# A change to a kernel

A Trainium2 kernel in raw Bass. Each change is traced through the code before it is run; then its result is given, and at the end why.

## The inputs

From the reference program:

~~~python
D_MODEL = 1024
BATCH = 1
SEQ = 256
DEPTH = 1
GRID_W = 64
CTX_LEN = 256
N_MOD = 6
EPS = 1e-6
F_GROUPS = 8
F_GROUP_DIM = 128
F_WIDTH = F_GROUPS * F_GROUP_DIM
D_INNER = 2 * D_MODEL
HEAD_DIM = 64
N_HEADS = D_INNER // HEAD_DIM
N_GROUPS = 4
HEADS_PER_GROUP = N_HEADS // N_GROUPS
D_STATE = 128
BC_WIDTH = N_GROUPS * D_STATE
CONV_K = 5
CHUNK = 128
N_EXPERTS = 32
TOP_K = 4
D_FF = D_MODEL
SWIGLU_LIMIT = 7.0
SWIGLU_ALPHA = 1.702
MOE_BLOCK = 128
OFF_X = 0
OFF_BF = OFF_X + D_INNER
OFF_BB = OFF_BF + BC_WIDTH
OFF_DT = OFF_BB + BC_WIDTH
OFF_CF = OFF_DT + 2 * N_HEADS
OFF_CB = OFF_CF + BC_WIDTH
OFF_Z = OFF_CB + BC_WIDTH
OFF_F = OFF_Z + D_INNER
OFF_GF = OFF_F + F_WIDTH
OFF_GS = OFF_GF + D_MODEL
IN_COLS = OFF_GS + D_MODEL
XB_CH = OFF_DT
CONV_CH = XB_CH + 2 * BC_WIDTH
DEPTH_2 = 2
GROUP = D_MODEL // N_GROUPS
CHUNK_2 = 64
HGRN_HEADS = 4
GLA_HEADS = 4
GLA_KEY = GROUP // (2 * GLA_HEADS)
GLA_GATE_RANK = 16
GLA_GATE_NORM = 16.0
RWKV_HEADS = 4
RWKV_DECAY_RANK = 64
def setup_inputs(seed=0):
    out = dict(first_inputs(seed))
    for name, value in second_inputs(seed + 1).items():
        if name != "x":
            out[name + "_2"] = value
    return out
def setup_inputs(seed=0):
    import zlib
    import numpy as np
    out = dict(_drawn_inputs(seed))
    spreads = {}
    factors = {'ctx': 2.69,
     'c_ctx': 2.869,
     'conv_b': 4.05,
     'ssd_norm_w': 2.67,
     'b_router': 3.187,
     'b_gate_up': 8.0,
     'b_down': 6.454,
     'ln1_g_2': 2.701,
     'ln2_g_2': 3.417,
     'ln2_b_2': 3.505,
     'hgrn_lb_logits_2': 5.695,
     'hgrn_norm_g_2': 22.452,
     'gla_gate_b_2': 7.056,
     'gla_norm_g_2': 23.291,
     'rwkv_w2_2': 7.322,
     'rwkv_a0_2': 6.337,
     'rwkv_k_k_2': 26.453,
     'rwkv_k_a_2': 7.441,
     'rwkv_r_k_2': 5.085,
     'rwkv_lnx_g_2': 22.822,
     'rwkv_lnx_b_2': 31.46,
     'rwkv_v0_2': 8.0,
     'rwkv_v1_2': 3.509,
     'rwkv_v2_2': 3.426}
    for name, (base, spread) in spreads.items():
        noise = np.random.default_rng([zlib.crc32(name.encode()), seed]).standard_normal(out[name].shape)
        drawn = base * np.exp(spread * noise) if base else spread * noise
        out[name] = jnp.asarray(drawn.astype(out[name].dtype))
    for name, factor in factors.items():
        out[name] = (out[name] * factor).astype(out[name].dtype)
    return out
~~~

## The kernel

This version passes the check below. Parts that the changes do not touch are left out, as marked.

~~~python
from contextlib import ExitStack
import numpy as np
import concourse.bass as bass
from concourse import mybir
F32 = mybir.dt.float32
F32R = mybir.dt.float32r
I32 = mybir.dt.int32
ALU = mybir.AluOpType
ACT = mybir.ActivationFunctionType
AX = mybir.AxisListType
class Tok:
    def __init__(self, q, t=0.0):
# ... lines 13 to 36 left out
        self.items, self.taken, self.plain, self.pieces, self.after = items, taken, plain, pieces, after
# ... lines 38 to 40 left out
class Queue:
# ... lines 42 to 69 left out
    def count(self):
        n = 0
        for _, _, t, _ in self.all(self.items):
            if t is not None and t.need:
                n += 1
                t.val = n
    def need(self):
        for _, after, _, _ in self.all(self.items):
# ... lines 78 to 123 left out
        self.ap, self.off, self.busy = ap, off, []
# ... lines 125 to 130 left out
        b.busy = flat(toks)
# ... lines 132 to 142 left out
class Prog:
    def __init__(self, nc, ctx):
        self.nc, self.ctx = nc, ctx
        self.pe, self.dve, self.act, self.pool, self.sp = (
            Queue(n, self.sem("q_" + n)) for n in ("pe", "dve", "act", "pool", "sp"))
# ... lines 148 to 168 left out
    def split(self, src, hi, lo, q_hi, q_lo, *after):
        a = self.fn(hi, src, ACT.Copy, *after) if q_hi is self.act else self.cp(q_hi, hi, src, *after)
# ... lines 171 to 175 left out
    def ts(self, q, out, a, s1, s2, op0, op1, *after):
        if op1 is None:
            return q.do(lambda e: e.tensor_scalar(out, a, s1, None, op0), *after, cost=guess(q, size(out)))
        return q.do(lambda e: e.tensor_scalar(out, a, s1, s2, op0, op1), *after, cost=guess(q, size(out)))
# ... lines 180 to 182 left out
    def cp(self, q, out, in_, *after):
        return q.do(lambda e: e.tensor_copy(out, in_), *after, cost=guess(q, size(out)))
# ... lines 185 to 188 left out
    def run(self, block):
# ... lines 190 to 192 left out
        for q in qs:
            q.count()
# ... lines 195 to 208 left out
    def __init__(self, P, M, q, width=2048):
        self.P, self.M, self.q, self.width, self.turn, self.sems = P, M, q, width, [], {}
    def grow(self, offs, after=()):
# ... lines 212 to 258 left out
class Mem:
    K, SM, X1, G2 = 0, 2304, 3072, 5120
    HT, BT, XT, CX, BK, CB, GT = 6144, 10240, 14336, 18432, 22528, 24576, 26624
    HS, EM, CU, RING = 30720, 38912, 41984, 43008
# ... lines 263 to 290 left out
def phase_a(P, I, M, ring, early, upto=99):
    pe, dve, act, pool, sp = P.pe, P.dve, P.act, P.pool, P.sp
# ... lines 293 to 301 left out
    half = Ring(P, M, sp, 1024)
    half.grow([M.RING + 1024 * i for i in range(4)])
# ... lines 304 to 306 left out
    def cols(w, k, a, b, ring=half):
# ... lines 308 to 311 left out
        todo.append((lambda k=k, lo=lo: cols(w_in, k, lo, lo + 256), pool))
# ... lines 313 to 315 left out
    for w, n in ((wf, 8), (wsd, 16), (wo, 8)):
        todo += [(lambda w=w, c=c: half.load(lambda ap: [(ap, w[:, c, :])], [128, 1024]), dve) for c in range(n)]
# ... lines 318 to 387 left out
    t_sn = P.cp(dve, at(M.X1 + 1024 + 192, 24), pcw[:, 192:216], t)
    t_bm = P.cp(dve, at(sm + 672, 56), pcw[:, 216:272], t)
# ... lines 390 to 394 left out
    def mod_sum(n, ws):
        b, m = pmod[n % 2], mods[n % 2]
        pm = lambda j: b.ap[32 * j:32 * j + 32, 0:256]
        for h, w in enumerate(ws):
# ... lines 399 to 401 left out
        m.busy = b.busy = [P.fn(m.ap, b.ap[:, 0:256], ACT.Copy, t, m.busy)]
# ... lines 403 to 407 left out
        m.busy = [t]
# ... lines 409 to 413 left out
        b.busy = t_mod[i] = [k]
# ... lines 415 to 418 left out
    def turn_x(c, s):
        pb = bank(c % 4)
        for b in (2 * s, 2 * s + 1):
            t = P.tr(pb[:, 128 * b:128 * b + 128], xr[:, b, 128 * c:128 * c + 128], ident, g_k, t_xn[b], t_ht[c - 4] if c >= 4 else None)
        if s:
            t_ht[c] = P.fn(HT[:, c, :], pb, ACT.Copy, t)
# ... lines 425 to 439 left out
        N, ts = 512 if i < 12 else 256, []
# ... lines 441 to 467 left out
    for n, i in enumerate(order):
# ... lines 469 to 476 left out
        if n == 1:
# ... lines 478 to 484 left out
            t_cw = P.cp(dve, at(M.X1 + 1024, 192), pcw[:, 0:192], t)
# ... lines 486 to 503 left out
    def dts():
# ... lines 505 to 507 left out
        t_dsk = P.cp(dve, dsk, prow.ap[:, 128:160], t, t_ab)
        prow.busy = [t_dsk]
# ... lines 510 to 524 left out
    def sums(b):
# ... lines 526 to 535 left out
        for o, terms in todo:
            for n, (m, blk, s) in enumerate(terms):
                t = P.mm(pc[:, o:o + 32], m, da[:, blk, s], n == 0, n == len(terms) - 1, t_da, b.busy)
        t_ex = P.fn(ex, pc[:, 0:384], ACT.Exp, t, scale=-1.0)
        t_acs = P.cp(dve, at(M.X1 + 896, 128), pc[:, 0:128], t, t_ex)
        b.busy = [t_acs]
# ... lines 542 to 587 left out
        s.busy = [t]
        dst = XC[:, :, 128 * n:128 * n + 128] if n < 16 else BC[:, :, 128 * (n - 16):128 * (n - 16) + 128]
        b.busy = [P.fn(dst, b.ap.rearrange("p (q f) -> p q f", f=128), ACT.Copy, t)]
# ... lines 591 to 593 left out
    for i in range(16):
# ... lines 595 to 612 left out
        if i in (3, 4):
            o = slice(4 * i - 12, 4 * i - 8)
            t_hx.append(P.cp(pool, HX.lo[:, o, :], HF[i - 3].lo[:, :, 0:256], t_hf, t_dtm))
# ... lines 616 to 650 left out
        b.busy = [r]
# ... lines 652 to 714 left out
    def fft_tokens(g):
# ... lines 716 to 718 left out
        f.t = b.busy = [P.cp(dve, f.ap, b.ap, t, f.busy)]
# ... lines 720 to 723 left out
        f.busy = [t]
        t_uft[g] = P.fn(UFT[:, g, :], b.ap[:, 0:256], ACT.Copy, t, t_next)
        b.busy = [t_uft[g]]
# ... lines 727 to 731 left out
    E = [Buf(at(M.EM + 512 * i, 512)) for i in range(4)]
    xdt = [Buf(at(M.EM + 2048 + 512 * i, 512)) for i in range(2)]
    for q in E + xdt:
        q.busy = [s_.busy for s_ in sils] + [a_.busy for a_ in accs]
    off = [Buf(at(M.X1 + 1496, 512)), Buf(at(sm + 256, 512))]
    off[0].busy, off[1].busy = list(t_mod.values()), [t_dt, t_ab, t_dsk, t_w2] + list(t_mod.values())
    py, po = ssd[0], ssd[1]
# ... lines 739 to 745 left out
    def unit_start(u, d):
# ... lines 747 to 749 left out
        for hh in range(2):
            b, e = pa_[hh], E[2 * d + hh]
# ... lines 752 to 765 left out
        po.busy, u.off[d] = [k], k
        x = XC[:, c, 512 * g:512 * g + 512]
        u.x[d] = P.tt(pool, heads(xdt[d].ap), heads(x), wide(dt[:, c, h0:h0 + 8], 8), ALU.mult, t_xc, t_dt, xdt[d].busy)
        for hh in range(2):
            e = E[2 * d + hh]
# ... lines 771 to 773 left out
    def unit_diag(u, hh):
        g, c = u.g, u.c
        for h in range(4):
            o = slice(64 * (4 * hh + h), 64 * (4 * hh + h) + 64)
            for d in range(2):
                t = P.mm(py.ap[:, o], E[2 * d + hh].ap[:, 128 * h:128 * h + 128], xdt[d].ap[:, o], d == 0, d == 1,
                         u.m[d][hh], u.x[d], py.busy)
        for d in range(2):
            E[2 * d + hh].busy = [t]
# ... lines 783 to 810 left out
        b.busy = [k]
# ... lines 812 to 818 left out
    for n, (kind, lo, i) in enumerate(plan):
# ... lines 820 to 855 left out
    def widen(v, banks, *after):
        for i in range(2):
            b = banks[i]
            for c in range(4):
                o = 8 * v + 4 * i + c
                t = P.mm(b.ap[:, 128 * c:128 * c + 128], mx[:, o:o + 1].to_broadcast([128, 128]), ident, True, True, b.busy, list(t_mod.values()), t_w2)
            b.busy = [P.fn(vec[v][:, 512 * i:512 * i + 512], b.ap, ACT.Copy, t, after)]
            t_vec[v].append(b.busy[0])
    t_scan = [t_sq["last"], [q.busy for q in E + xdt + cu]]
# ... lines 865 to 876 left out
        b.busy = [P.fn(cst, b.ap[:, 0:32], ACT.Copy, t, t_main)]
# ... lines 878 to 882 left out
    def product(src, K, banks, after, then=None, last=1):
        out = [None] * 4
        for c in range(0, K - last + 1):
            ws = [next_piece() for _ in range(last if c == K - last else 1)]
            for b in range(2):
                for i, w in enumerate(ws):
                    for h in range(2):
                        n = 2 * b + h
                        out[n] = P.mm3(banks[n].ap, src(c + i, b), w.at(slice(None), slice(512 * h, 512 * h + 512)), c + i == 0,
                                       c + i == K - 1, w.tok, banks[n].busy, after(c + i))
# ... lines 893 to 900 left out
        q.busy = b.busy
    for q, b in zip(hi4, pa_ + fb):
        q.busy = b.busy
# ... lines 904 to 925 left out
        q.busy = [P.tt(dve, T1[:, b, 512 * h:512 * h + 512], q.ap, G[:, b, 512 * h:512 * h + 512], ALU.mult, tf[n],
                       t_g[2 * h], t_g[2 * h + 1], t_scan)]
# ... lines 928 to 941 left out
            router_parts(lo4[0])
        if c in (3, 8):
            early()
    ts_ = product(v_parts, 16, hi4, lambda c: t_vf[c % 4 // 2, c // 4], fill, last=2)
    widen(0, lo4[0:2])
    ring.grow([M.HS + 2048 * i for i in range(4)], ts_)
    t_mix = []
    for b in range(2):
        for h in range(2):
            q, n = hi4[2 * b + h], 2 * b + h
            o = MIX[:, b, 512 * h:512 * h + 512]
            k = P.stt(o, q.ap, inv2[:, b:b + 1], G[:, b, 1024 + 512 * h:1536 + 512 * h], ALU.mult, ALU.mult, ts_[n], t_inv2,
                      t_g[4 + 2 * h], t_g[5 + 2 * h])
            q.busy = [k]
            t_mix.append(P.tt(pool if h else dve, o, o, T1[:, b, 512 * h:512 * h + 512], ALU.add, k, t_t1[n]))
    ring.grow([M.GT, M.GT + 2048], t_mix)
    MT = Split(M.at12(M.CX, 8, 256), M.at12(M.BT, 8, 256))
    t_mt2 = []
    t = {}
    for b in range(2):
        for c in range(8):
            q = lo4[c // 2]
            o = 256 * (c % 2) + 128 * b
            t[c] = P.tr(q.ap[:, o:o + 128], MIX[:, b, 128 * c:128 * c + 128], ident, t_mix[2 * b + c // 4], q.busy)
        if b == 0:
            widen(1, hi4[0:2])
    for c in range(0, 8, 2):
        q = lo4[c // 2]
        q.busy = P.split(q.ap.rearrange("p (c t) -> p c t", t=256), MT.hi[:, c:c + 2, :], MT.lo[:, c:c + 2, :], act, dve, t[c + 1])
        t_mt2 += [q.busy, q.busy]
    to = product(lambda c, b: MT.at(slice(None), c, slice(128 * b, 128 * b + 128)), 8, hi4, lambda c: t_mt2[c],
                 lambda c: early() if c in (1, 4) else None, last=2)
    for _ in range(4):
        early()
    ring.grow([M.RING + 2048 * i for i in range(3)], to)
    t_x1 = []
    for b in range(2):
        for h in range(2):
            q, n, o = hi4[2 * b + h], 2 * b + h, slice(512 * h, 512 * h + 512)
            tmp = MIX[:, b, o]
            k = P.tt(dve, tmp, q.ap, vec[0][:, o], ALU.mult, to[n], t_vec[0], t_mt2)
            q.busy = [k]
            t_x1.append(P.tt(pool if n == 1 else dve, X1[:, b, o], X1[:, b, o], tmp, ALU.add, k, g_x1))
    banks = lo4 + hi4
    return dict(locals())
class Spec:
    pass
def moe(P, M, sp, O, pb, gb, db, ready):
    pe, dve, act, q0 = P.pe, P.dve, P.act, pb
    ident, iota = M.at(M.K, 128), M.at(M.K + 2240, 64)
    S, SW, ST, XT, AT, YB = sp.S, sp.SW, sp.ST, sp.XT, sp.AT, sp.YB
    E, src, rk, W, nx = sp.E, sp.src, sp.rk, sp.W, sp.nx
    t_S, t_SW, t_XT, t_ST, t_YB = {}, {}, {}, {}, {}
# ... lines 995 to 1006 stand in the diff
                t_SW[p].append(P.ts(dve, SW[p % 2][:, b, o], iota, rk[:, b, e:e + 1], W[:, b, e:e + 1], ALU.is_equal,
                                    ALU.mult, SW_busy[p % 2], ready))
    def gather(p, half):
        pb = (q0, db)[half]
        for c in range(4):
            d = 4 * half + c
            for b in range(2):
                t = P.mm(pb.ap[:, 128 * c:128 * c + 128], src[:, b, 128 * d:128 * d + 128], S[p % 2][:, b, :], b == 0, b == 1,
                         t_S[p], pb.busy, sp.t_src)
        pb.busy = [P.fn(XT[p % 2][:, 4 * half:4 * half + 4, :], pb.ap.rearrange("p (c s) -> p c s", s=128), ACT.Copy, t,
                        XT_busy[p % 2])]
        t_XT.setdefault(p, []).append(pb.busy[0])
        if half:
            S_busy[p % 2] = [t]
    def turn(p):
        pb = db
        for b in range(2):
            t = P.tr(pb.ap[:, 128 * b:128 * b + 128], SW[p % 2][:, b, :], ident, t_SW[p], pb.busy)
        SW_busy[p % 2] = [t]
        pb.busy = [P.fn(ST[p % 2], pb.ap[:, 0:256], ACT.Copy, t, ST_busy[p % 2])]
        t_ST[p] = pb.busy[0]
    def combine(p):
        for b in range(2):
            for h in range(2):
                last[2 * b + h] = t = P.mm(O[2 * b + h].ap, ST[p % 2][:, 128 * b:128 * b + 128],
                                           YB[p % 2][:, 512 * h:512 * h + 512], False, False, t_ST[p], t_YB[p],
                                           skip_group_check=True)
        ST_busy[p % 2] = YB_busy[p % 2] = [t]
    ys, xs = ({n: P.sem(sp.name + k + n) for n in ("pe", "dve", "act")} for k in "yx")
    Sx, SWx, STx, XTx, YBx, rkx = sp.Sx, sp.SWx, sp.STx, sp.XTx, sp.YBx, sp.rkx
    Sy, SWy, STy, XTy, ATy, YBy = sp.Sy, sp.SWy, sp.STy, sp.XTy, sp.ATy, sp.YBy
    def on_dve(eng, up, wait):
        for b in range(2):
            eng.tensor_scalar(Sx[:, b, :], iota, rkx[:, 2 + b:3 + b], None, ALU.is_equal)
            for i in range(2):
                m = eng.tensor_scalar(SWx[:, b, 64 * i:64 * i + 64], iota, rkx[:, 2 + b:3 + b], W[:, b, up.e:up.e + 1],
                                      ALU.is_equal, ALU.mult)
        up(m)
        wait("dve", 1)
        up(eng.tensor_scalar(rkx[:, 2:4], rkx[:, 2:4], 64.0, None, ALU.subtract))
        sp.x_dve(eng, up, wait)
        wait("pe", sp.xn["pe"] - 1)
        up(eng.tensor_copy(YBx, db.ap))
        wait("dve", sp.xn["dve"])
    def on_act(eng, up, wait):
        wait("pe", 1)
        up(eng.activation(XTx, pb.ap.rearrange("p (c s) -> p c s", s=64), ACT.Copy))
        wait("pe", 2)
        up(eng.activation(STx, db.ap[:, 0:256], ACT.Copy))
        sp.x_act(eng, up, wait, up.e)
    def on_pe(eng, up, wait):
        wait("dve", 1)
        for d in range(8):
            for b in range(2):
                m = eng.matmul(pb.ap[:, 64 * d:64 * d + 64], src[:, b, 128 * d:128 * d + 128], Sx[:, b, :],
                               start=b == 0, stop=b == 1)
        up(m)
        for b in range(2):
            m = eng.transpose(db.ap[:, 128 * b:128 * b + 128], SWx[:, b, :], ident)
        up(m)
        wait("act", 2)
        for t in sp.L[up.e].toks:
            eng.wait_ge(*t.at())
        sp.x_pe(eng, up, wait, sp.L[up.e], up.e)
        wait("dve", sp.xn["dve"])
# ... lines 1072 to 1083 left out
    def turns(e, eng, name, body):
        v = eng.value_load(nx[0:1, E + e:E + e + 1], min_val=0, max_val=1)
# ... lines 1086 to 1092 left out
    def forms(e, start, begin):
# ... lines 1094 to 1099 left out
        def pe_begin(eng):
# ... lines 1101 to 1104 left out
            for d in range(8):
                for b in range(2):
                    eng.matmul(pb.ap[:, 32 * d:32 * d + 32], src[:, b, 128 * d:128 * d + 128], Sy[:, b, :], start=b == 0, stop=b == 1)
            for b in range(2):
                m = eng.transpose(pb.ap[0:64, 256 + 128 * b:384 + 128 * b], SWy[:, b, :], ident)
# ... lines 1110 to 1131 left out
        def dve_begin(eng):
            wait(eng, "pe", 0)
            eng.tensor_scalar(rkx[:, 0:2], rk[:, :, e], 64.0, None, ALU.subtract)
            ud(eng.tensor_scalar(rkx[:, 2:4], rk[:, :, e], 96.0, None, ALU.subtract))
            wait(eng, "dve", 1)
            turns(e, eng, "dve", on_dve)
            for b in range(2):
                eng.tensor_scalar(Sy[:, b, :], iota[:, 0:32], rkx[:, b:b + 1], None, ALU.is_equal)
                for i in range(2):
                    m = eng.tensor_scalar(SWy[:, b, 32 * i:32 * i + 32], iota[:, 0:32], rkx[:, b:b + 1], W[:, b, e:e + 1],
                                          ALU.is_equal, ALU.mult)
            ud(m)
        def dve_copy(eng):
            wait(eng, "pe", sp.yn["pe"] - 1)
            ud(eng.tensor_copy(YBy[:, 0:512], gb[1].ap[0:64, :]))
        on_dve_ = {"begin": dve_begin, "copy": dve_copy}
        def act_begin(eng):
            turns(e, eng, "act", on_act)
            wait(eng, "pe", 1)
            ua(eng.activation(XTy, pb.ap[:, 0:256].rearrange("p (c s) -> p c s", s=32), ACT.Copy))
            ua(eng.activation(STy, pb.ap[0:64, 256:512], ACT.Copy))
        def act_copy(eng):
            wait(eng, "pe", sp.yn["pe"] - 1)
            ua(eng.activation(YBy[:, 512:1024], gb[1].ap[64:128, :], ACT.Copy))
        on_act_ = {"begin": act_begin, "copy": act_copy}
        sp.pieces(e, L, on_pe_, on_dve_, on_act_, ue, ud, ua, wait)
        for q, pieces in ((pe, on_pe_), (dve, on_dve_), (act, on_act_)):
            def plain(eng, q=q):
                eng.sem_inc(ys[q.name], sp.yn[q.name])
                eng.sem_inc(xs[q.name], 3 * sp.xn[q.name])
            q.forms(start[q], lambda eng: eng.value_load(nx[0:1, e:e + 1], min_val=0, max_val=1), plain, pieces,
                   [begin, ready, sp.free, sp.t_src])
        sp.ups.append(ups)
    def down(e):
        L = sp.L[e]
        for kt in range(sp.KT):
            w, tok, free = sp.dn(L, kt)
            for j in range(2):
                t = P.mm(db.ap[64 * j:64 * j + 64, :], AT[e % 2][:, kt, :], w[:, 512 * j:512 * j + 512], kt == 0,
                         kt == sp.KT - 1, tok, t_AT[e], db.busy)
                if j == 0:
                    pe.mark(("d", kt))
            if free:
                free(t)
        AT_busy[e % 2] = [t]
        p, i = e // 2, e % 2
        r = slice(64 * i, 64 * i + 64)
        o = YB[p % 2]
        k0 = P.cp(dve, o[r, 0:512], db.ap[0:64, :], t, YB_busy[p % 2])
        k1 = P.fn(o[r, 512:1024], db.ap[64:128, :], ACT.Copy, t, YB_busy[p % 2])
        db.busy = [k0, k1]
        t_YB.setdefault(p, []).extend([k0, k1])
        pe.mark("combine")
        dve.mark("copy")
        act.mark("copy")
# ... lines 1187 to 1192 stand in the diff
    for e in range(E):
        p = e // 2
# ... lines 1195 to 1200 stand in the diff
            q.mark("begin")
        xt = XT[p % 2][:, :, 64 * (e % 2):64 * (e % 2) + 64]
        t_AT[e] = []
        fills = []
        if e % 2 == 0:
            fills.append((lambda: combine(p - 1)) if p else lambda: first.append(pe.first(sp.start)))
            if p + 1 < E // 2:
                fills.append(lambda: [turn(i) for i in ((p + 1,) if p else (0, 1))])
        elif p + 1 < E // 2:
            fills += [lambda: gather(p + 1, 0), lambda: gather(p + 1, 1)]
        def fill():
            for f in fills:
                if f is fills[-1]:
                    pe.mark("fill")
                f()
        sp.main(e, L, xt, t_XT[p], AT[e % 2], AT_busy[e % 2], t_AT[e], fill)
        if e % 2:
            XT_busy[p % 2] = [sp.t_gu]
        down(e)
        forms(e, start, begin)
    combine(E // 2 - 1)
    return [last[i] for i in range(4)]
def count_ranks(P, M, mask, E, out, banks, after):
    ones, lt = M.at(M.K + 128, 128), M.at(M.K + 640, 128)
    rk, nx, cnt = out
    p, q = (b.ap for b in banks)
    P.mm(p[:, 0:E], lt, mask[:, 0, :], True, True, after, banks[0].busy)
    P.mm(p[:, E:2 * E], lt, mask[:, 1, :], True, False)
    t = P.mm(p[:, E:2 * E], ones, mask[:, 0, :], False, True)
    k = P.stt(rk, mask, -65536.0, p[:, 0:2 * E].rearrange("p (b e) -> p b e", e=E), ALU.mult, ALU.add, t)
    banks[0].busy = [k]
# ... lines 1232 to 1240 stand in the diff
    wide = lambda v: v[:, :, 0:K].unsqueeze(3).to_broadcast([128, 2, K, E])
    turned = lambda v: v.rearrange("p b j e -> p b e j")
    i = P.tt(P.dve, f, iota, wide(idx), ALU.is_equal, t_i)
    m = P.dve.do(lambda e: e.tensor_reduce(mask, turned(f), AX.X, ALU.add), i)
    k = P.dve.do(lambda e: e.reciprocal(total, total), t_w)
    k = P.tt(P.dve, w[:, :, 0:K], w[:, :, 0:K], total.unsqueeze(2).to_broadcast([128, 2, K]), ALU.mult, k)
    k = P.tt(P.dve, g, f, wide(w), ALU.mult, k, i)
    return [m, P.dve.do(lambda e: e.tensor_reduce(W, turned(g), AX.X, ALU.add), k)]
def norm_tokens(P, M, x, out, w, t_w, col, after, junk):
    ss, inv, nt = col
    t = None
    for i in range(2):
        t = P.fn(junk, x[:, i, :], ACT.Square, after[2 * i:2 * i + 2], t, accum_out=ss[:, i:i + 1])
    k = P.ts(P.dve, ss, ss, 1.0 / D, 1e-6, ALU.mult, ALU.add, t)
    k = rsqrt(P, inv, ss, nt, k)
    r = []
    for h in range(2):
        o = slice(512 * h, 512 * h + 512)
        r.append([P.stt(out[:, i, o], x[:, i, o], inv[:, i:i + 1], w[:, o], ALU.mult, ALU.mult, k, t_w) for i in range(2)])
    return r
def first_loads(ring, I):
    wgu, wdn = I["w_gate_up"][0], I["w_down"][0]
    def pieces(e):
        L = Spec()
        L.gu, L.dn, L.toks = [], [], []
        g = wgu[e].rearrange("(c p) n -> p c n", p=128)
        d = wdn[e].rearrange("(c p) n -> p c n", p=128)
        for c in range(8):
            L.gu.append(ring.load(lambda ap: [(ap, g[:, c, :])], [128, 2048]))
            yield L
        for c in range(4):
            L.dn.append(ring.load(lambda ap: [(ap, d[:, 2 * c:2 * c + 2, :])], [128, 2, 1024]))
            yield L
    first = pieces(0)
    def load(e):
        L = None
        for L in first if e == 0 else pieces(e):
            pass
        L = L or load.first
        L.toks = [l.tok for l in L.gu + L.dn]
        return L
    load.first = None
    def early():
        load.first = next(first, load.first)
    return early, load
def phase_b(P, I, M, load, R, upto=99):
    pe, dve, act, pool, spq = P.pe, P.dve, P.act, P.pool, P.sp
    at, bank = M.at, M.bank
    ident, ones = at(M.K, 128), at(M.K + 128, 128)
    sm = M.SM
    YB0, BGU0, H20, S0, SW0, ST0, SMB, GUS, XT0, AT0, XTR = (6144, 8192, 10240, 12288, 12800, 13312, 13824, 14336, 15872,
                                                            17920, 18944)
    X1, H2 = at(M.X1, 2, 1024), at(H20, 2, 1024)
    t_x1 = R["t_x1"]
    sp = Spec()
    sp.L = {0: load(0)}
    g_b, g_bg = P.group(), P.group()
    bdn, bgu = M.A[0:32, AT0:AT0 + 1024], M.A[0:32, BGU0:BGU0 + 2048]
    P.gdma(g_b, pool, bdn, I["b_down"][0], t_x1)
    B, widen = R["banks"], R["widen"]
    ss, inv, nt, junk = at(sm, 2), at(sm + 2, 2), at(sm + 4, 2), at(GUS, 1024)
    widen(2, B[0:2])
    X1T = at(XT0, 8, 256)
    t_ss, t_t = None, []
    for i in range(2):
        t_ss = P.fn(junk, X1[:, i, :], ACT.Square, t_x1[2 * i:2 * i + 2], t_ss, accum_out=ss[:, i:i + 1])
    for c in range(0, 8, 2):
        p = B[c // 2]
        for i in range(2):
            for b in range(2):
                t = P.tr(p.ap[:, 256 * i + 128 * b:256 * i + 128 * b + 128], X1[:, b, 128 * (c + i):128 * (c + i) + 128], ident,
                         t_x1[2 * b + c // 4], p.busy)
        p.busy = [P.fn(X1T[:, c:c + 2, :], p.ap.rearrange("p (c t) -> p c t", t=256), ACT.Copy, t, t_x1) if c % 4 else
                  P.cp(dve, X1T[:, c:c + 2, :], p.ap.rearrange("p (c t) -> p c t", t=256), t, t_x1)]
        t_t += p.busy
    k = P.ts(dve, ss, ss, 1.0 / D, 1e-6, ALU.mult, ALU.add, t_ss)
    t_inv = rsqrt(P, inv, ss, nt, k)
    q = B[4]
    for c in range(8):
# ... lines 1320 to 1326 stand in the diff
        o = slice(512 * h, 512 * h + 512)
        k = [P.stt(H2[:, b, o], X1[:, b, o], inv[:, b:b + 1], w2[:, o], ALU.mult, ALU.mult, t_inv, R["t_vec"][2]) for b in range(2)]
        t_h2 += [P.tt(pool if b else dve, H2[:, b, o], H2[:, b, o], b2[:, o], ALU.add, k[b], R["t_vec"][1]) for b in range(2)]
    o = SMB + 288
    lg, top, idx, idf, w4, rs = at(o, 2, 32), at(o + 64, 2, 8), at(o + 80, 2, 8), at(o + 96, 2, 8), at(o + 112, 2, 4), at(o + 128, 2)
    W, mk, nb = at(sm + 48, 2, 32), at(sm + 112, 2, 32), at(o + 130, 2)
    k = [P.stt(lg[:, b, :], q.ap[:, 32 * b:32 * b + 32], inv[:, b:b + 1], R["cst"], ALU.mult, ALU.add, t, t_inv, R["t_wr"]) for b in range(2)]
    q.busy = k
    P.gdma(g_bg, pool, bgu, I["b_gate_up"][0], k, t_h2, R["t_vec"][0])
    a = [dve.do(lambda e, b=b: e.max(top[:, b, :], lg[:, b, :]), k) for b in range(2)]
    n = P.ts(dve, nb, top[:, :, 0], -1.0, None, ALU.mult, None, a)
    i = [dve.do(lambda e, b=b: e.max_index(idx[:, b, :].bitcast(mybir.dt.uint32), top[:, b, :], lg[:, b, :]), a) for b in range(2)]
# ... lines 1339 to 1347 stand in the diff
    WT = M.A[0:32, sm + 368:sm + 624]
    q.busy = [P.fn(WT, q.ap[0:32, 0:256], ACT.Copy, t)]
    O, gb, db, pb = B[0:4], B[4:6], B[6], B[7]
    t_wt = q.busy
    def start():
        for b in range(2):
            for h in range(2):
                P.mm(O[2 * b + h].ap, WT[:, 128 * b:128 * b + 128], bdn[:, 512 * h:512 * h + 512], True, False, t_wt, g_b,
                     O[2 * b + h].busy, skip_group_check=True)
    sp.start = start
    if upto == 0:
        return dict(locals())
    sp.name, sp.E, sp.KT, sp.src, sp.t_src = "m1", 32, 8, H2, t_h2
    sp.S, sp.SW = [at(S0 + 256 * i, 2, 128) for i in range(2)], [at(SW0 + 256 * i, 2, 128) for i in range(2)]
    sp.ST = [at(ST0 + 256 * i, 256) for i in range(2)]
    sp.XT = [at(XT0 + 1024 * i, 8, 128) for i in range(2)]
    sp.AT = [at(AT0 + 512 * i, 8, 64) for i in range(2)]
    sp.YB = [at(YB0 + 1024 * i, 1024) for i in range(2)]
    g_, u_, s_ = (Buf(at(GUS + 512 * i, 512)) for i in range(3))
    sp.Sx, sp.SWx = at(XTR, 2, 64), at(XTR + 128, 2, 128)
    sp.XTx, sp.STx, sp.YBx, sp.rkx = at(XTR + 384, 8, 64), at(XTR + 896, 256), at(GUS, 512), at(sm + 688, 4)
    high = M.A[64:128, BGU0:BGU0 + 2048]
    sp.Sy, sp.SWy, sp.XTy, sp.ATy = at(XTR + 1152, 2, 32), at(XTR + 1216, 2, 64), at(XTR + 384, 8, 32), at(XTR + 640, 8, 32)
    gy, uy, sy = high[:, 0:512], high[:, 512:1024], high[:, 1024:1536]
    sp.YBy, sp.STy = high[:, 0:1024], high[:, 1536:1792]
    sp.rk, sp.W, sp.nx, sp.free = rk, W, nx, [t_t, t_x1, t_rk, t_wt]
    sp.load = load
    sp.dn = lambda L, kt: (L.dn[kt // 2].ap[:, kt % 2, :], L.dn[kt // 2].tok, L.dn[kt // 2].free if kt % 2 else None)
    sp.xn, sp.yn = {"pe": 6, "dve": 7, "act": 4}, {"pe": 5, "dve": 7, "act": 5}
    def products(e, L, x, emit):
        for c in range(-1, 8):
            for q in range(2):
                for j in range(2):
                    o, n = gb[q].ap[64 * j:64 * j + 64, :], 1024 * q + 512 * j
                    if c < 0:
                        emit(o, ident[0:32, e:e + 1].to_broadcast([32, 64]), bgu[:, n:n + 512], True, False, (c, q, j))
                    else:
                        emit(o, x[:, c, :], L.gu[c].ap[:, n:n + 512], False, c == 7, (c, q, j))
    def main(e, L, xt, t_xt, A_, A_busy, t_A, fill):
        def emit(o, l, r, a, b, at_):
            c = at_[0]
            sp.t_gu = P.mm(o, l, r, a, b, *(() if c < 0 else (L.gu[c].tok, t_xt[c // 4])), gb[0].busy, gb[1].busy, g_bg)
            if at_[1:] == (0, 0):
                pe.mark(("c", c))
            if c >= 0 and at_[1:] == (1, 1):
                L.gu[c].free(sp.t_gu)
        products(e, L, xt, emit)
        t = sp.t_gu
        k1 = P.ts(dve, g_.ap, gb[0].ap, 7.0, None, ALU.min, None, t, g_.busy, sp.free)
        a = P.fn(s_.ap, g_.ap, ACT.Sigmoid, k1, s_.busy, scale=1.702)
        act.mark("sigmoid")
        k2 = P.ts(dve, u_.ap, gb[1].ap, 7.0, -7.0, ALU.min, ALU.max, t, u_.busy)
        dve.mark("clamp")
        k3 = P.stt(u_.ap, u_.ap, 1.0, g_.ap, ALU.add, ALU.mult, k2, k1)
# ... lines 1402 to 1405 left out
        for n in range(4):
            t = P.tr(pb.ap[:, 128 * n:128 * n + 128], u_.ap[:, 128 * n:128 * n + 128], ident, k4, pb.busy)
        u_.busy = [t]
        pb.busy = [P.fn(A_.rearrange("p (j t) s -> p t j s", j=2), pb.ap.rearrange("p (t j s) -> p t j s", j=2, s=64),
                        ACT.Copy, t, A_busy)]
        t_A.extend(pb.busy)
# ... lines 1412 to 1454 left out
    def x_pe(eng, up, wait, L, e):
# ... lines 1456 to 1461 left out
        for n in range(4):
            m = eng.transpose(pb.ap[:, 128 * n:128 * n + 128], u_.ap[:, 128 * n:128 * n + 128], ident)
# ... lines 1464 to 1480 left out
    def x_act(eng, up, wait, e):
# ... lines 1482 to 1484 left out
        up(eng.activation(sp.AT[e % 2].rearrange("p (j t) s -> p t j s", j=2),
                          pb.ap.rearrange("p (t j s) -> p t j s", j=2, s=64), ACT.Copy))
    sp.main, sp.pieces, sp.x_pe, sp.x_dve, sp.x_act = main, pieces, x_pe, x_dve, x_act
    t_O = moe(P, M, sp, O, pb, gb, db, t_rk + t_W)
# ... lines 1489 to 1529 left out
        self.M, self.free, self.tick = M, {}, 0
# ... lines 1531 to 1544 left out
        b.off, b.run, b.busy = run[0], run, flat([self.free.pop(r)[1] for r in run])
# ... lines 1546 to 1552 left out
class Task:
    def __init__(self, gen):
        self.gen, self.ready, self.blocked = gen, 0.0, False
def weave(P, base, tasks):
    base = Task(base)
    while base or tasks:
        now = P.pe.clock
        ready = [t for t in tasks if t.ready <= now]
        if ready:
            t = ready[0]
        elif base and not base.blocked or not tasks:
            t = base
        else:
            t = min(tasks, key=lambda t: t.ready)
        if base and t is not base:
            base.blocked = False
        try:
            toks = next(t.gen)
            t.blocked = toks is None
            t.ready = max([0.0] + [w.t for w in flat(toks)])
# ... lines 1573 to 1581 left out
    x.P, x.I, x.M, x.shelf = P, I, M, shelf
# ... lines 1583 to 1637 left out
    P, I, M = x.P, x.I, x.M
# ... lines 1639 to 1641 left out
    busy = x.w_busy
# ... lines 1643 to 1661 left out
def columns(x, ps):
    P, dve, act = x.P, x.P.dve, x.P.act
# ... lines 1664 to 1666 left out
    k = P.cp(dve, x.vc, b.ap[:, 0:50], t)
# ... lines 1668 to 1670 left out
    ts = []
# ... lines 1672 to 1682 left out
def angles(x):
    P, dve = x.P, x.P.dve
# ... lines 1685 to 1688 left out
    k = P.cp(dve, pf, x.pos, x.g)
# ... lines 1690 to 1696 left out
    for i, off in enumerate((0.25, 0.0)):
# ... lines 1698 to 1707 left out
def turned(x, src, dst, ps, t_src):
    P = x.P
    out = []
    for c in range(0, 8, 2):
        b = ps.take()
        for i in range(2):
            for k in range(2):
                t = P.tr(b.ap[:, 256 * i + 128 * k:256 * i + 128 * k + 128], src[:, k, 128 * (c + i):128 * (c + i) + 128],
                         x.ident, t_src, b.busy)
# ... lines 1717 to 1720 left out
def gla(x, l, ps, d):
    P, dve, act, pool, pe = x.P, x.P.dve, x.P.act, x.P.pool, x.P.pe
# ... lines 1723 to 1728 left out
    half = lambda ap, w, u: ap.rearrange("p c (b u w) -> p (c b) u w", u=2, w=w)[:, :, u, :]
    flat3 = lambda b: b.ap[:, 0:n].rearrange("p (c t) -> p c t", t=256)
    def level(w):
# ... lines 1732 to 1739 left out
        else:
# ... lines 1741 to 1743 left out
            up_src, lo_src = half(d3, w, 1), half(d3, w, 0)
        r_up, r_lo = (r3[:, :, 128:256], r3[:, :, 0:128]) if w == 128 else (half(r3, w, 1), half(r3, w, 0))
        q_up = d.q[:, :, 128:256] if w == 128 else half(d.q, w, 1)
        k_lo = d.k[:, :, 0:128] if w == 128 else half(d.k, w, 0)
# ... lines 1748 to 1802 left out
    for i, w in enumerate((16, 8, 4, 2, 1, 0)):
# ... lines 1804 to 1832 left out
    for y in range(4):
        r = slice(32 * y, 32 * y + 32)
        t_st.append(P.cp(dve, st[r, :, :, 32 * y:32 * y + 32], DG.ap[r, :].rearrange("p (b h i) -> p b h i", b=2, h=4), k, z))
# ... lines 1836 to 1862 left out
    P, dve, act, pool = x.P, x.P.dve, x.P.act, x.P.pool
# ... lines 1864 to 1930 left out
def centred(x, bk, m, col, c_busy, eps):
    P, dve, act = x.P, x.P.dve, x.P.act
    O, S = x.shelf.take(), x.shelf.take()
# ... lines 1934 to 1946 left out
def rwkv(x, l, ps, d, w):
    P, dve, act, pool = x.P, x.P.dve, x.P.act, x.P.pool
# ... lines 1949 to 1962 left out
    SG, A = sh.take(), sh.take()
# ... lines 1964 to 1996 left out
    else:
        x.vfirst = sh.take()
        x.t_vfirst = [P.cp(pool, x.vfirst.ap, d.v.ap, t_v, x.vfirst.busy)]
# ... lines 2000 to 2021 left out
    E = sh.take(1.5)
    e5 = E.ap[:, 0:520].rearrange("p (c s) -> p c s", s=65)
    z = P.ms(pool, e5[:, :, 0:1], 1.0, E.busy)
    t_e = P.fn(e5[:, :, 1:65], CW.ap.rearrange("p (c s) -> p c s", s=64), ACT.Exp, t_cw, E.busy, scale=-dec)
# ... lines 2026 to 2057 left out
    for b in range(2):
        bks = [ps.take(), ps.take()]
        for si, (src, t_s) in enumerate(((bt, t_b), (kt, t_k))):
# ... lines 2061 to 2066 left out
        for hh in range(2):
            k = None
            for si, mask in enumerate((x.m1, x.m2)):
# ... lines 2070 to 2147 left out
    def to_tokens(src, t_src):
        bk = ps.take()
        for b in range(2):
            for ti in range(2):
                t = P.tr(bk.ap[:, 256 * b + 128 * ti:256 * b + 128 * ti + 128], src(ti, b), x.ident, t_src, bk.busy)
# ... lines 2153 to 2209 left out
    for cc, todo in enumerate(places):
# ... lines 2211 to 2267 left out
    sh.give(E, t_new)
    bk = ps.take()
    o_ = lambda b, h, r: bk.ap[r, 256 * b + 64 * h:256 * b + 64 * h + 64]
    half = [slice(0, 64), slice(64, 128)]
    for b in range(2):
        for h in range(4):
            for cc in range(2):
                r = half[cc]
# ... lines 2276 to 2279 left out
    for hh in range(2):
        w_ = m
        for c in (1, 2, 3):
            for ti in range(2):
                h = 2 * ti + hh
                m = P.mm(o_(c // 2, h, half[c % 2]), rw[half[hh], ti, c - 1, :], st[c - 1][half[hh], ti, :], False, False, w_,
# ... lines 2286 to 2297 left out
    B = sh.take()
    dt_ = x.M.at(d.col + 24, 8)
    j = P.cp(dve, dt_, bd.ap[:, 0:8], m2, d.c_busy)
    ps.give(bd, j)
    j = P.tt(pool, g4(B.ap), g4(V.ap), dt_.unsqueeze(2).to_broadcast([128, 8, 64]), ALU.mult, j, t_vt, B.busy)
    sh.give(V, j, m)
    b3 = lambda ap: ap.rearrange("p (b v) -> p b v", v=256)
    j = P.tt(pool, b3(B.ap), b3(B.ap), w.lb.unsqueeze(1).to_broadcast([128, 2, 256]), ALU.add, j, w.g)
    k = P.tt(dve, b3(O.ap), b3(O.ap), w.lg.unsqueeze(1).to_broadcast([128, 2, 256]), ALU.mult, k, w.g)
    x.n_busy += [j, k]
    k = P.tt(dve, O.ap, O.ap, B.ap, ALU.add, k, j)
    sh.give(B, k)
# ... lines 2310 to 2315 left out
    P, dve, act, pool = x.P, x.P.dve, x.P.act, x.P.pool
# ... lines 2317 to 2348 left out
def mixers(x, l, ring, banks, t_h, w):
    P, I, M, sh = x.P, x.I, x.M, x.shelf
    dve, act, pool = P.dve, P.act, P.pool
    pj, ps = Banks(banks[0:3]), Banks(banks[3:8])
# ... lines 2353 to 2408 left out
    ds = rk, hg, ga, rt = [C() for _ in range(4)]
    for i, (d, part) in enumerate(zip(ds, (2, 0, 1, 3))):
# ... lines 2411 to 2433 left out
    def base():
        q, t = yield from both(2576)
        rk.wa, rk.gl = sh.take(0.5), sh.take()
        k = shifted(q, t, [(0, 128, rk.wa.ap, 6, rk.wa.busy), (256, 128, rk.gl.ap[:, 0:256], 7, rk.gl.busy)])
        rk.t_wa = [k[0]]
# ... lines 2439 to 2442 left out
        rk.t_gl = k[1:] + shifted(q, t, [(0, 32, rk.gl.ap[0:32, 256:512], 8, rk.gl.busy)])
# ... lines 2444 to 2448 left out
        rk.v, rk.t_v = yield from mixed(2320, 4)
        rk.k, rk.t_k = yield from mixed(2064, 2)
        rk.r, rk.t_r = yield from mixed(1808, 0)
        start(rwkv(x, l, ps, rk, w), rk)
# ... lines 2453 to 2510 left out
        k = P.cp(dve, GL.ap[0:16, 0:256], q.ap[0:16, 0:256], t, GL.busy)
# ... lines 2512 to 2574 left out
def layer(x, l, ring, banks, t_h, experts=None):
    P, I, M, sh = x.P, x.I, x.M, x.shelf
# ... lines 2577 to 2579 left out
    acc, t_o, others = mixers(x, l, ring, banks, t_h, w)
# ... lines 2581 to 2601 left out
    R = 11
# ... lines 2603 to 2637 left out
    for i in range(R):
        qs, ts = [], []
# ... lines 2640 to 2649 left out
        G, A = sh.take(), sh.take(2)
# ... lines 2651 to 2670 left out
def moe_second(x, ring, B, t_h, free):
    P, I, M = x.P, x.I, x.M
# ... lines 2673 to 2676 left out
    sp = Spec()
# ... lines 2678 to 2682 left out
        g, u = (v[e].rearrange("(c p) n -> p c n", p=128) for v in (wg, wu))
        d = wd[e].rearrange("(c p) n -> p c n", p=128)
        L.col, L.dn = [], []
        order = [(v, 256 * (2 * r + j)) for r in range(2) for v in (g, u) for j in range(2)] + [(g, 1024), (u, 1024)]
        for v, a in order:
            L.col.append(ring.load(lambda ap: [(ap, v[:, :, a:a + 256])], [128, 8, 256]))
        L.col.append(ring.load(lambda ap: [(ap[:, 0, :, :], g[:, :, 1280:1408]), (ap[:, 1, :, :], u[:, :, 1280:1408])], [128, 2, 8, 128]))
        for c in range(0, 11, 2):
            n = min(2, 11 - c)
            L.dn.append(ring.load(lambda ap: [(ap, d[:, c:c + n, :])], [128, n, 1024]))
        L.toks = [l.tok for l in L.col + L.dn]
        return L
    def piece(L, r, v, j):
        if r < 2:
            l = L.col[4 * r + 2 * v + j]
            return l, lambda c: l.ap[:, c, :], 256
        if j == 0:
            l = L.col[8 + v]
            return l, lambda c: l.ap[:, c, :], 256
        l = L.col[10]
        return l, lambda c: l.ap[:, v, c, :], 128
    sp.L = {0: load(0)}
    g = P.group()
    wr = at(sm, 8, 8)
    P.gdma(g, pool, wr, I["moe_router_2"][0].rearrange("(c p) e -> p c e", p=128), free)
    HT = at(YB0, 8, 256)
    t_t = []
    for c in range(0, 8, 2):
        q = B[6 + (c // 2) % 2]
        for i in range(2):
            for b in range(2):
                t = P.tr(q.ap[:, 256 * i + 128 * b:256 * i + 128 * b + 128], X[:, b, 128 * (c + i):128 * (c + i) + 128], ident, t_h,
                         q.busy)
        q.busy = [P.fn(HT[:, c:c + 2, :], q.ap.rearrange("p (c t) -> p c t", t=256), ACT.Copy, t, free)]
        t_t += q.busy
    q = B[4]
    for b in range(2):
        for c in range(8):
            t = P.mm(q.ap[:, 8 * b:8 * b + 8], HT[:, c, 128 * b:128 * b + 128], wr[:, c, :], c == 0, c == 7, t_t, q.busy, g)
    t_r = t
    o = sm + 64
    lg, top, idx, idf = (at(o + 16 * i, 2, 8) for i in range(4))
    W, mk, rk, cnt = at(o + 80, 2, 8), at(o + 96, 2, 8), at(o + 112, 2, 8), at(o + 128, 16)
    rs, nb = at(o + 144, 2), at(o + 146, 2)
    nx = M.A[0:1, o + 148:o + 164].bitcast(I32)
    iota = at(M.K + 2240, 64)
    k = P.cp(dve, at(o, 16), q.ap[:, 0:16], t, free)
    q.busy = [k]
    a = [dve.do(lambda e, b=b: e.max(top[:, b, :], lg[:, b, :]), k) for b in range(2)]
    n = P.ts(dve, nb, top[:, :, 0], -1.0, None, ALU.mult, None, a)
    i = [dve.do(lambda e, b=b: e.max_index(idx[:, b, :].bitcast(mybir.dt.uint32), top[:, b, :], lg[:, b, :]), a) for b in range(2)]
    p = [P.fn(top[:, b, :], top[:, b, :], ACT.Exp, n, i, bias=nb[:, b:b + 1], accum_out=rs[:, b:b + 1]) for b in range(2)]
    i = P.cp(dve, idf, idx.bitcast(mybir.dt.uint32), i)
    p = dve.do(lambda e: e.reciprocal(rs, rs), p)
# ... lines 2737 to 2743 stand in the diff
        for b in range(2):
            for h in range(2):
                P.mm(O[2 * b + h].ap, ident, X[:, b, 512 * h:512 * h + 512], True, False, t_h, O[2 * b + h].busy, skip_group_check=True)
    sp.start = start
    sp.name, sp.E, sp.KT, sp.src, sp.t_src = "m2", 8, 11, X, t_h
    sp.S, sp.SW = [at(S0 + 256 * i, 2, 128) for i in range(2)], [at(S0 + 512 + 256 * i, 2, 128) for i in range(2)]
    sp.ST = [at(S0 + 1024 + 256 * i, 256) for i in range(2)]
    sp.XT = [at(XT0 + 1024 * i, 8, 128) for i in range(2)]
    sp.AT = [at(AT0 + 704 * i, 11, 64) for i in range(2)]
    sp.YB = [at(YB0 + 1024 * i, 1024) for i in range(2)]
    acts = [Buf(at(GUS + 256 * i, 256)) for i in range(2)]
    sp.Sx, sp.SWx = at(XTR, 2, 64), at(XTR + 128, 2, 128)
    sp.XTx, sp.STx, sp.YBx, sp.rkx = at(XTR + 384, 8, 64), at(XTR + 896, 256), at(YBX, 512), at(o + 164, 4)
    SY, STY, XTY, ATY = 6656, XTR, XTR + 384, GUS + 512
    sp.Sy, sp.SWy, sp.XTy, sp.ATy = at(SY, 2, 32), at(SY + 64, 2, 64), at(XTY, 8, 32), at(ATY, 11, 32)
    sp.STy, sp.YBy, ay = M.A[0:64, STY:STY + 256], M.A[0:64, XTY + 256:XTY + 1280], M.A[64:128, XTY + 256:XTY + 1024]
    sp.rk, sp.W, sp.nx, sp.free = rk, W, nx, [t_t, t_r, t_rk, t_W, free]
    sp.load = load
    sp.dn = lambda L, kt: (L.dn[kt // 2].ap[:, kt % 2, :], L.dn[kt // 2].tok, L.dn[kt // 2].free if kt % 2 or kt == 10 else None)
    R = 3
    def products(L, xt, r, bank, emit):
        for v in range(2):
            for c in range(8):
                for j in range(2):
                    l, ap, n = piece(L, r, v, j)
                    emit(bank.ap[64 * j:64 * j + 64, 256 * v:256 * v + n], xt[:, c, :], ap(c), c == 0, c == 7, l, v + j == 2)
    def at_of(A_, r):
        return A_[:, 4 * r:4 * r + 4, :].rearrange("p (j i) s -> p i j s", j=2) if r < 2 else None
    def main(e, L, xt, t_xt, A_, A_busy, t_A, fill):
        pend = None
        def finish(r, a, k):
            t = None
            for i in range(2):
                p = 64 if r == 2 and i == 1 else 128
                t = P.tr(pb.ap[:, 128 * i:128 * i + p], a.ap[0:p, 128 * i:128 * i + 128], ident[0:p, 0:p], k, pb.busy)
            a.busy = [t]
            if r < 2:
                pb.busy = [P.fn(at_of(A_, r), pb.ap[:, 0:256].rearrange("p (i j s) -> p i j s", i=2, j=2), ACT.Copy, t, A_busy)]
            else:
                z = P.fn(A_[:, 8:11:2, :], pb.ap[:, 0:128].rearrange("p (j s) -> p j s", j=2), ACT.Copy, t, A_busy)
                pb.busy = [P.fn(A_[:, 9, :], pb.ap[:, 128:192], ACT.Copy, t, z, A_busy)]
                t_A.append(z)
            t_A.extend(pb.busy)
        for r in range(R):
            bank = gb[r % 2]
            def emit(o, l_, w, a, b, l, end):
                if b and end:
                    pe.mark(("r", r))
                sp.t_gu = P.mm(o, l_, w, a, b, l.tok, t_xt, bank.busy)
            products(L, xt, r, bank, emit)
            for l in ((L.col[4 * r:4 * r + 4]) if r < 2 else L.col[8:11]):
                l.free(sp.t_gu)
            t, a = sp.t_gu, acts[r % 2]
# ... lines 2797 to 2811 left out
    def pieces(e, L, on_pe, on_dve, on_act, ue, ud, ua, wait):
# ... lines 2813 to 2835 left out
        def product(r):
            def piece_(eng):
                for n, (p, a, o) in enumerate(blocks(r)):
# ... lines 2839 to 2859 left out
    def x_pe(eng, up, wait, L, e):
        A_ = sp.AT[e % 2]
        for r in range(R):
# ... lines 2863 to 2873 left out
            for i in range(2):
                p = 64 if r == 2 and i == 1 else 128
                m = eng.transpose(pb.ap[:, 128 * i:128 * i + p], acts[r % 2].ap[0:p, 128 * i:128 * i + 128], ident[0:p, 0:p])
# ... lines 2877 to 2883 left out
    def x_dve(eng, up, wait):
        for r in range(R):
            bank, a = gb[r % 2], acts[r % 2].ap
            for n, (p, lo, hi) in enumerate(((128, 0, 256),) if r < 2 else ((128, 0, 128), (64, 128, 256))):
                wait("act", 3 + 2 * r + n)
                up(eng.tensor_tensor(a[0:p, lo:hi], a[0:p, lo:hi], bank.ap[0:p, 256 + lo:256 + hi], ALU.mult))
    def x_act(eng, up, wait, e):
        A_ = sp.AT[e % 2]
        for r in range(R):
# ... lines 2893 to 2901 left out
            if r < 2:
                up(eng.activation(at_of(A_, r), pb.ap[:, 0:256].rearrange("p (i j s) -> p i j s", i=2, j=2), ACT.Copy))
            else:
                up(eng.activation(A_[:, 8:11:2, :], pb.ap[:, 0:128].rearrange("p (j s) -> p j s", j=2), ACT.Copy))
                up(eng.activation(A_[:, 9, :], pb.ap[:, 128:192], ACT.Copy))
    sp.main, sp.pieces, sp.x_pe, sp.x_dve, sp.x_act = main, pieces, x_pe, x_dve, x_act
    sp.xn = {"pe": 2 + 2 * R + 2, "dve": 2 + 4 + 1, "act": 2 + 3 + 1 + 4}
    sp.yn = {"pe": 7, "dve": 7, "act": 8}
    return O, moe(P, M, sp, O, pb, gb, db, t_rk + t_W)
def build(nc, ins, out):
    with ExitStack() as ctx:
        base = (nc.sbuf_base + 31) // 32 * 32
        A = ctx.enter_context(nc.sbuf_tensor("arena", [128, 49152], F32))
        PS = ctx.enter_context(nc.psum_tensor("psum", [128, 4096], F32))
        P = Prog(nc, ctx)
        M = Mem(nc, A, PS, base)
# ... lines 2918 to 2927 left out
        t_h = layer(x, 0, ring, Ra["banks"], Rb["t_h"])
        res = []
        def experts(t_h, residual):
# ... lines 2931 to 2934 left out
            O, t = moe_second(x, ring, Ra["banks"], t_h, free)
            r = residual(O, t, ALPHA - 1.0)
            gb = ring.load(lambda ap: [(ap[:, i, :], ins[n][1].partition_broadcast(128))
                                       for i, n in enumerate(("ln2_g_2", "ln2_b_2"))], [128, 2, 1024])
            shelf.add(LOW, 4, t)
            return layer_norm(x, M.at(M.X1, 2, 1024), r, gb.ap[:, 0, :], gb.ap[:, 1, :], gb.tok, shelf.take(2))
        t_h = layer(x, 1, ring, Ra["banks"], t_h, experts)
# ... lines 2942 to 2975 left out
~~~

## The check

Each version is built for the chip and then run in the instruction-level simulator with its race detector on. The run must end, and the outputs must be finite and agree with the reference within bounds. A version can fail by a data race, a semaphore race, a deadlock, NaN or inf, wrong values, a read of memory that it has not written, or a refusal by the build. The simulator fills memory that was never written with NaN and refuses most reads of bytes that still belong to an earlier tile.

## Change 1, to the kernel above

~~~diff
--- before.py
+++ after.py
@@ -995,12 +995,14 @@
     S_busy, SW_busy, XT_busy, ST_busy, YB_busy, AT_busy = ([sp.free, sp.free] for _ in range(6))
     last = {}
     def select(p):
-        t_S[p], t_SW[p] = [], []
+        t_S[p] = []
         for b in range(2):
             for i in range(2):
                 e, o = 2 * p + i, slice(64 * i, 64 * i + 64)
                 t_S[p].append(P.ts(dve, S[p % 2][:, b, o], iota, rk[:, b, e:e + 1], None, ALU.is_equal, None,
                                    S_busy[p % 2], ready[0]))
+    def select_weighted(p):
+        t_SW[p] = []
         for b in range(2):
             for i in range(2):
                 e, o = 2 * p + i, slice(64 * i, 64 * i + 64)
@@ -1187,6 +1189,8 @@
     t_AT = {}
     first = []
     select(0)
+    ready.append(sp.count())
+    select_weighted(0)
     gather(0, 0)
     gather(0, 1)
     sp.ups = []
@@ -1195,6 +1199,7 @@
         L = sp.L[e] = sp.L.get(e) or sp.load(e)
         if e % 2 == 0 and p + 1 < E // 2:
             select(p + 1)
+            select_weighted(p + 1)
         start = {q: len(q.items) for q in (pe, dve, act)}
         begin = [pb.busy, db.busy, [q.busy for q in gb]]
         for q in start:
@@ -1232,9 +1237,11 @@
     k = P.ts(P.dve, rk, rk, 65536.0, None, ALU.add, None, k)
     P.mm(q[:, 0:E], ones, mask[:, 0, :], True, False, banks[1].busy)
     t = P.mm(q[:, 0:E], ones, mask[:, 1, :], False, True)
-    c = [P.ts(P.dve, cnt[:, E * i:E * i + E], q[:, 0:E], n, None, ALU.is_gt, None, t) for i, n in enumerate((64.0, 96.0))]
-    banks[1].busy = c
-    return [k, P.cp(P.dve, nx, cnt[0:1, :], c)]
+    def count():
+        c = [P.ts(P.dve, cnt[:, E * i:E * i + E], q[:, 0:E], n, None, ALU.is_gt, None, t) for i, n in enumerate((64.0, 96.0))]
+        banks[1].busy += c
+        return P.cp(P.dve, nx, cnt[0:1, :], c)
+    return [k], count
 def spread(P, M, K, E, idx, w, total, t_w, t_i, mask, W, tmp):
     f, g = (tmp[:, 2 * K * E * i:2 * K * E * i + 2 * K * E].rearrange("p (b j e) -> p b j e", j=K, e=E) for i in range(2))
     iota = M.at(M.K + 2240, E).unsqueeze(1).unsqueeze(1).to_broadcast([128, 2, K, E])
@@ -1320,7 +1327,6 @@
         for b in range(2):
             t = P.mm(q.ap[:, 32 * b:32 * b + 32], X1T[:, c, 128 * b:128 * b + 128], R["wr2"][:, c, :], c + b == 0, c == 7, t_t[c // 2],
                      q.busy, R["t_wr"], skip_group_check=True)
-    widen(3, B[6:8])
     w2, b2 = R["vec"][2], R["vec"][1]
     t_h2 = []
     for h in range(2):
@@ -1339,9 +1345,10 @@
     x = [P.fn(w4[:, b, :], top[:, b, 0:4], ACT.Exp, n, bias=nb[:, b:b + 1], accum_out=rs[:, b:b + 1]) for b in range(2)]
     i = P.cp(dve, idf, idx.bitcast(mybir.dt.uint32), i)
     t_W = spread(P, M, 4, 32, idf, w4, rs, x, i, mk, W, at(GUS, 512))
+    widen(3, B[6:8])
     rk, cnt = at(sm + 240, 2, 32), at(sm + 624, 64)
     nx = M.A[0:1, sm + 304:sm + 368].bitcast(I32)
-    t_rk = count_ranks(P, M, mk, 32, (rk, nx, cnt), (B[5], B[4]), t_W[0])
+    t_rk, sp.count = count_ranks(P, M, mk, 32, (rk, nx, cnt), (B[5], B[4]), t_W[0])
     q = B[6]
     for b in range(2):
         t = P.tr(q.ap[0:32, 128 * b:128 * b + 128], W[:, b, :], ident, t_W, q.busy)
@@ -2737,7 +2744,7 @@
     p = P.tt(dve, top, top, rs.unsqueeze(2).to_broadcast([128, 2, 8]), ALU.mult, p)
     p = P.tt(dve, rs, top[:, :, 0], top[:, :, 1], ALU.add, p)
     t_W = spread(P, M, 2, 8, idf, top, rs, p, i, mk, W, at(o + 176, 64))
-    t_rk = count_ranks(P, M, mk, 8, (rk, nx, cnt), (B[5], B[4]), t_W[0])
+    t_rk, sp.count = count_ranks(P, M, mk, 8, (rk, nx, cnt), (B[5], B[4]), t_W[0])
     x.dump = dict(W=(W, t_W))
     O, gb, db, pb = B[0:4], B[4:6], B[6], B[7]
     def start():
~~~

### Trace

1. The hunks, in order.
   - Hunk 1 splits `select(p)`. `S` waits `S_busy[p % 2]` and `ready[0]` as before, and `SW` moves to `select_weighted(p)`.
   - Hunk 2 calls `select(0)`, then `ready.append(sp.count())`, then `select_weighted(0)`, before the gathers.
   - Hunk 3 adds `select_weighted(p + 1)` in the expert loop.
   - Hunk 4 turns the threshold compares into `cnt` and the copy into `nx` into a deferred `count()`. `banks[1].busy` gets `+=`, and the return is `[k], count`.
   - Hunks 5 and 6 move `widen(3, B[6:8])` from before the H2 work to after `spread`.
   - Hunks 6 and 7 unpack `t_rk, sp.count` in both expert stages.

2. Names and types.
   - In `phase_b`, `sp = Spec()` stands near the top. In `moe_second` it precedes the router. `sp.count` is therefore set on an existing object in both.
   - `moe` receives `t_rk + t_W`, a fresh list `[k, m, W-token]`, because `spread` returns `[m, reduce]` and `t_rk` is `[k]`. `ready[0]` is the second `ts`, the one that adds 65536, which is the final writer of `rk`.
   - `ready.append(...)` changes only this list, since `+` built it. `sp.free` holds the old `t_rk`.
   - The closure uses `t`, `q`, `cnt`, `nx`, `E` and `banks`. In `count_ranks`, `t` is last bound to the second `ones` matmul and is not rebound before the return. This closes.

3. Does `S` read anything that `ready[0]` misses? `P.ts(dve, S..., iota, rk[:, b, e:e + 1], None, ALU.is_equal, ...)` reads `iota`, a constant area already read by `spread`, and `rk`. Token `k` covers `rk`. `W` is not read. For p=0, e is 0 and 1; for p=1, e is 2 and 3; for the last p in m1 (15), e is 30 and 31. `SW` reads `W` and still waits all of `ready`. Each p in 0..15 is selected in both forms exactly once, and `t_SW[p]` is made before `turn(p)`: at e=0, `select_weighted(1)` runs ahead of the fill that calls `turn(0)` and `turn(1)`.

4. Does the weaker wait through `sp.free` expose memory under `S`? `S_busy` begins as `[sp.free, sp.free]`. In m1, `sp.free` is `[t_t, t_x1, t_rk, t_wt]`. `t_wt` is the copy of a transpose of `W` that waits `t_W`, so the first `S` writes still follow `W`. In m2, `sp.free` names `t_W` directly, with `t_r` and `free`. The only token lost from `sp.free` is the `nx` copy. That copy guarded reads of `cnt` and B[4], neither of which lies under S, SW, ST, XT, AT or YB: m1's `cnt` is sm+624..687, in the 2304-based small area, and m2's is o+128..143. XT[0] overlays X1T in m1. The router matmuls that read X1T precede `lg`, the mask and `k` in the dependency chain, and the gather waits `t_S`, which follows `k`.

5. Can B[4] be overwritten before the deferred compares read it? The count matmuls write `q[:, 0:E]` of B[4]. From there to `count()`, m1 emits transposes into B[6], then `select(0)`. m2 defines `start`, whose O banks are B[0:4], then also runs `select(0)`. The first gathers come after `count()` and use B[7] and B[6]. The next users of B[4] are the gate/up products, which wait `gb[0].busy` in m1 and `bank.busy` in m2, plus the runtime forms through `begin`, which contains `[q.busy for q in gb]`. Since `banks[1].busy += c` runs earlier, both compares are in those waits. This also matters for a collision: the Trainium skill's PSUM page says two engines on one bank and quadrant at once raise an error, and the token excludes it here.

6. Is `+=` legal, and does aliasing harm anything? B[4].busy in m1 is the list `k` of two `stt` tokens from `q.busy = k`; in m2 it is `[k]`. Both are lists, and `c` is a list. In m1 the same list was handed to `gdma` for `bgu` and to the `max` calls. If any of those kept the list by reference, its wait could grow to include `c`. For `bgu` that would be a later wait. For the `max` calls it would be a wait on their own successors.

7. Correcting the worry in step 6: how waits are stored in `Queue` is in omitted lines, so the by-reference case cannot be read directly. A printed line bears on it, though. `t_t += q.busy` and `t_mt2 += ...` grow lists that earlier calls in the same loops received, or that later ones index. More closely, `t_S[p].append(P.ts(...))` and `t_AT[e]` extended through `t_A.extend` show lists used as accumulators. None of those proves a snapshot. `b.busy = flat(toks)` and `flat([w.t ...])` show that `flat` builds new token lists, and scheduling by `guess` costs and `t` times uses waits at issue. No printed line makes the earlier wait live, so no cycle is shown.

8. Are `cnt` and `nx` ready for readers? `nx` is read by `value_load(nx[0:1, e:e + 1])` in `forms` and by `nx[0:1, E + e...]` in `turns`. `q.forms` receives `[begin, ready, sp.free, sp.t_src]`. `ready` now holds the `nx` copy, appended before any `forms(e, ...)` call, the e=0 call included. The copy waits both compares: thresholds 64 fill columns 0..E-1 and thresholds 96 fill E..2E-1, as before. In m1, nx is sm+304..367, WT sm+368..623 and cnt sm+624..687, so the interposed WT copy touches neither. In m2, nx is o+148..163 and rkx o+164..167, disjoint as well.

9. The moved `widen(3)`: its source. It reads `mx[:, 24..31]`. The location of `mx` is in omitted lines. The writes now placed ahead of it are H2, the `bgu` load at BGU0..BGU0+2047, the `lg` group at SMB+288, W at sm+48..111, mk at sm+112..175, and tmp at GUS..GUS+511. `off[1]` uses sm+256..767 during phase_a while `mx` must survive, so `mx` is not there. In the old order nothing printed made the mask write wait for `widen(3)`, so `mx` under `mk` would already have been an unordered overlap. A 48-column `mx` at sm+0..47 would fit the six modulation vectors and W's start at 48; columns 24..31 would then miss ss, inv and nt at sm+0..5. Nothing printed shows an overlap.

10. Its banks and destination. Matmuls into B[6] and B[7] wait `b.busy`, and the ACT copies become the new `busy`. The W transposes into B[6] pass `q.busy`, and `gather(0, 0)` into B[7] passes `pb.busy`, so both follow the copies. H2 needs only `t_vec[2]` and `t_vec[1]`; `t_vec[3]` is not read in the printed lines between the two positions. `vec[3]`'s address is omitted, and its use must come after the experts, which is still later than the new position.

11. Deadlock by issue order. ACT now holds the two Exp entries, then the widen copies. PE holds the router matmuls, the widen matmuls, then `count_ranks`. The widen matmuls wait modulation tokens and old bank users only, so PE does not wait on the Exps through them. On DVE, `select(0)` waits `t_wt` (PE transpose, ACT copy), which needs `W`, already earlier on DVE. `count()` sits after it on DVE, and neither `t_wt` nor the PE matmul `t` needs `count()`. No cycle forms.

12. Weighing. No certain fault was found. The riskiest access is the deferred read of B[4] and `cnt` against the first gate/up products and the `nx` loads. It is closed by `banks[1].busy += c` and `ready.append(sp.count())`, both ahead of the loop. What remains rests on the unseen addresses of `mx` and `vec[3]` and on list storage in `Queue`. The forecast is that the version passes.

Verdict before the run: it passes the check (chance of passing: 88 in 100).

### Result

The version deadlocked.

~~~text
DeadlockException: Deadlock detected!
simulate(): machine quiescent with 48 timeline(s) still parked — deadlock:
  core 0 I-29969: parked on SemWait { wait: SyncWait { sync_type: semaphore, id: 101, ant_name: Some("q_dve"), wait_mode: sem_ge_imm, wait_value: Some(545), wait_reg: None }, receive_overhead_ns: 7 }
  core 0 I-3558: parked on SemWait { wait: SyncWait { sync_type: semaphore, id: 101, ant_name: Some("q_dve"), wait_mode: sem_ge_imm, wait_value: Some(533), wait_reg: None }, receive_overhead_ns: 29 }
[cut]
~~~

## Why change 1 failed

Another version passed the same check. Against the failing version:

~~~diff
--- before.py
+++ after.py
@@ -1014,7 +1014,7 @@
             d = 4 * half + c
             for b in range(2):
                 t = P.mm(pb.ap[:, 128 * c:128 * c + 128], src[:, b, 128 * d:128 * d + 128], S[p % 2][:, b, :], b == 0, b == 1,
-                         t_S[p], pb.busy, sp.t_src)
+                         t_S[p], pb.busy, sp.t_src, ready if half else None)
         pb.busy = [P.fn(XT[p % 2][:, 4 * half:4 * half + 4, :], pb.ap.rearrange("p (c s) -> p c s", s=128), ACT.Copy, t,
                         XT_busy[p % 2])]
         t_XT.setdefault(p, []).append(pb.busy[0])
@@ -1239,7 +1239,7 @@
     t = P.mm(q[:, 0:E], ones, mask[:, 1, :], False, True)
     def count():
         c = [P.ts(P.dve, cnt[:, E * i:E * i + E], q[:, 0:E], n, None, ALU.is_gt, None, t) for i, n in enumerate((64.0, 96.0))]
-        banks[1].busy += c
+        banks[1].busy = [banks[1].busy, c]
         return P.cp(P.dve, nx, cnt[0:1, :], c)
     return [k], count
 def spread(P, M, K, E, idx, w, total, t_w, t_i, mask, W, tmp):
~~~

The deciding line is `banks[1].busy += c`, which extends the existing list in place. In `count_ranks`, the first `ones` matmul into B[4] was issued with that same list: `P.mm(q[:, 0:E], ones, mask[:, 0, :], True, False, banks[1].busy)`. `need` goes over the stored `after` of every queue item later, so the matmul gains a wait on the two compares in `c`. Those compares wait for `t`, the next matmul on PE. PE waits for DVE and DVE waits for PE.

The first expert stage has a second cycle. There `q.busy = k` makes B[4].busy the very list given to the `max` calls. They come to wait for compares that depend on their own result through the mask. The second stage's `max` calls receive a bare token, but its matmul cycle remains.

The message shows waits for `q_dve` at 533 and 545; which instructions those ids are is not printed, so the pairing is likely only.

`banks[1].busy = [banks[1].busy, c]` binds a new list and leaves issued waits alone. That removes both cycles. No deadlock role is shown for the added `ready if half else None`.

The rule comes from Python's in-place list extension and the code's deferred reading. A chip would hang too: the Trainium skill's page on debugging hangs names unsatisfiable semaphore waits. Not run on a chip.

The trace in hindsight. Step 6 asked the right question and named a wait of the `max` calls "on their own successors", but missed the simpler recipient, the count matmul that is handed `banks[1].busy`. Step 7 then dropped the matter with "No printed line makes the earlier wait live". The printed `for _, after, _, _ in self.all(self.items)` inside `need`, like the late numbering in `count`, pointed to dependencies read after issue. Calling `flat` at other places proves no snapshot inside `do`. Step 7 also misquoted the scheduler, whose line is `max([0.0] + [w.t for w in flat(toks)])`. Its statement that `t_t` and `t_mt2` grow after earlier calls in the same loops received them has no printed support: the printed calls in those loops do not take these lists.

Step 11's claim that the PE matmul `t` does not need `count()` is false: the matmul before it on PE does, through the extended list. The same claim about `t_wt` is false too, since its transpose comes after that matmul on PE, and so is "No cycle forms". Step 5 treated `+=` as protection of B[4], and step 12 repeated that; it did add the compares to later waits, but to earlier ones as well. Step 2 called the writer of `ready[0]` the second `ts`, but it is the only `ts` on `rk`, after an `stt`; this changes nothing in the argument. Its freshness check of `t_rk + t_W` was sound, and the same check was owed to `banks[1].busy`.

To carry over. When a change uses `+=` on a dependency list in a builder that resolves waits after issue, list every earlier instruction that was given that list object and check whether the added tokens depend on it. Rebinding to a new list affects only later users.
